# A change to a kernel

A Trainium2 kernel in Tile for eight cores. Each change is traced through the code before it is run; then its result is given, and at the end why.

## The inputs

From the reference program:

~~~python
D_MODEL = 1024
BATCH = 1
SEQ = 512
DEPTH = 1
D_MIX = D_MODEL
D_HGRN = D_MIX // 2
HGRN_HEAD_DIM = 128
HGRN_HEADS = D_HGRN // HGRN_HEAD_DIM
HGRN_CHUNK = 64
D_ATTN = D_MIX - D_HGRN
ATTN_HEAD_DIM = 64
ATTN_HEADS = D_ATTN // ATTN_HEAD_DIM
DILATED_PATTERNS = ((128, 1), (512, 4), (2048, 16))
D_IN_PROJ = 4 * D_HGRN + 3 * D_ATTN
N_EXPERTS = 32
TOP_K = 4
D_EXPERT = D_MODEL
SWIGLU_ALPHA = 1.702
SWIGLU_LIMIT = 7.0
MOE_BLOCK = 128
NORM_EPS = 1e-6
kernel_name = 'hymba_hgrn2_dilated_moe_block'
_drawn_inputs = setup_float32
def setup_float32(seed: int = 0) -> dict:
    key = jax.random.key(0)
    ks = jax.random.split(key, 16)
    f32 = jnp.float32
    nrm = lambda k, shape, scale: jax.random.normal(k, shape, f32) * scale
    return {
        'x': jax.random.normal(ks[0], (BATCH, SEQ, D_MODEL), f32),
        'norm1_g': 1.0 + nrm(ks[1], (DEPTH, D_MODEL), 0.02),
        'w_in': nrm(ks[2], (DEPTH, D_MODEL, D_IN_PROJ), D_MODEL ** -0.5),
        'hgrn_lb_logits': nrm(ks[3], (DEPTH + 1, D_HGRN), 0.5),
        'hgrn_norm_g': 1.0 + nrm(ks[4], (DEPTH, D_HGRN), 0.02),
        'attn_norm_g': 1.0 + nrm(ks[5], (DEPTH, D_ATTN), 0.02),
        'w_out': nrm(ks[6], (DEPTH, D_MIX, D_MODEL), D_MIX ** -0.5),
        'norm2_g': 1.0 + nrm(ks[7], (DEPTH, D_MODEL), 0.02),
        'router_w': nrm(ks[8], (DEPTH, D_MODEL, N_EXPERTS), D_MODEL ** -0.5),
        'router_b': nrm(ks[9], (DEPTH, N_EXPERTS), 0.01),
        'w_up': nrm(ks[10], (DEPTH, N_EXPERTS, D_MODEL, 2 * D_EXPERT), D_MODEL ** -0.5),
        'b_up': nrm(ks[11], (DEPTH, N_EXPERTS, 2 * D_EXPERT), 0.01),
        'w_down': nrm(ks[12], (DEPTH, N_EXPERTS, D_EXPERT, D_MODEL), D_EXPERT ** -0.5),
        'b_down': nrm(ks[13], (DEPTH, N_EXPERTS, D_MODEL), 0.01),
        'final_norm_g': 1.0 + nrm(ks[14], (D_MODEL,), 0.02),
    }
def setup_float32(seed=0):
    import zlib
    import numpy as np
    out = dict(_drawn_inputs(seed))
    spreads = {}
    factors = {'hgrn_norm_g': 3.163, 'b_up': 8.0, 'b_down': 8.0, 'final_norm_g': 2.872}
    for name, (base, spread) in spreads.items():
        noise = np.random.default_rng([zlib.crc32(name.encode()), seed]).standard_normal(out[name].shape)
        drawn = base * np.exp(spread * noise) if base else spread * noise
        out[name] = __import__('jax').numpy.asarray(drawn.astype(out[name].dtype))
    for name, factor in factors.items():
        out[name] = (out[name] * factor).astype(out[name].dtype)
    return out
def setup_inputs():
    return {k: jnp.asarray(v).astype(jnp.bfloat16) for k, v in setup_float32(0).items()}
~~~

## The kernel

This version passes the check below.

~~~python
import numpy as np
import ml_dtypes
import concourse.bass as bass
import concourse.tile as tile
from concourse import mybir
F32 = mybir.dt.float32
BF16 = mybir.dt.bfloat16
F16 = mybir.dt.float16
U8 = mybir.dt.uint8
I32 = mybir.dt.int32
ALU = mybir.AluOpType
ACTF = mybir.ActivationFunctionType
AX = mybir.AxisListType
NP_BF16 = ml_dtypes.bfloat16
EPS = 1e-6
CAP = 64
LOG_FLOOR = float(np.exp(-10.0))
P = 128
GROUPS = [list(range(8))]
def input_shard_spec():
    s8 = ("core_a", "core_b", "hbm")
    return {
        "w_up": (None, s8, None, None),
        "b_up": (None, s8, None),
        "w_down": (None, s8, None, None),
    }
def _consts():
    q = np.arange(P)[:, None]
    k = np.arange(P)[None, :]
    def mult(off):
        d = q - k + off
        c = ((d >= 0) & (d <= 128)).astype(np.uint8)
        c += (d >= 0) & (d % 4 == 0)
        c += (d >= 0) & (d % 16 == 0)
        return c
    codes = np.concatenate([mult(256), mult(128), mult(0)], axis=1)
    ustrict = (q < k).astype(NP_BF16)
    iota1 = np.tile(np.where(np.arange(P) < CAP, np.arange(1, P + 1), -9984)[None, :], (P, 1)).astype(NP_BF16)
    ident = np.eye(P).astype(NP_BF16)
    return np.concatenate([ident, ustrict, iota1], axis=1), codes
def kernel(tc, ins, outs):
    nc = tc.nc
    out = outs[0]
    V, S, G, T, SP = nc.vector, nc.scalar, nc.gpsimd, nc.tensor, nc.sync
    cb_np, cc_np = _consts()
    cb_d = nc.inline_tensor(cb_np, name="cb")
    cc_d = nc.inline_tensor(cc_np, name="cc")
    x_d = ins["x"][0]
    w_in_d = ins["w_in"][0]
    pid = nc.partition_id()
    import contextlib
    with contextlib.ExitStack() as es, nc.allow_non_contiguous_dma("small strided loads"), nc.allow_low_precision("16-bit pipeline"):
        wpool = es.enter_context(tc.sbuf_pool(name="wexp", bufs=2))
        cpool = es.enter_context(tc.sbuf_pool(name="const", bufs=1))
        ppool = es.enter_context(tc.psum_pool(name="psum", bufs=1))
        wox = contextlib.ExitStack()
        wopool = wox.enter_context(tc.sbuf_pool(name="wo", bufs=1, side="right"))
        mix = contextlib.ExitStack()
        def ps(tag, shape, dt=F32, bufs=2):
            return ppool.tile(shape, dt, name=tag, tag=tag, bufs=bufs)
        S.preload_act_table_set("natural_log_exp_and_others")
        zw = cpool.tile([P, 128], BF16, name="zw")
        V.memset(zw[:], 0.0)
        cb = cpool.tile([P, 384], BF16, name="cbt")
        ident = cb[:, 0:128]
        ustrict = cb[:, 128:256]
        iota1 = cb[:, 256:384]
        onesb = cpool.tile([P, P], BF16, name="onesb")
        ones = onesb[:]
        V.memset(ones, 1.0)
        sel = cpool.tile([P, 4, 64], BF16, name="sel")
        identf = cpool.tile([P, P], F32, name="identf")
        identh = cpool.tile([P, P], F16, name="identh")
        xrT = cpool.tile([P, 8, 64], BF16, name="xrT")
        grow = cpool.tile([16, P], BF16, name="grow")
        gcol = cpool.tile([P, 16], F32, name="gcol")
        gcatf = gcol[:, 0:8]
        g2f = gcol[:, 8:16]
        rw = cpool.tile([P, 8, 32], BF16, name="rw")
        rwf = cpool.tile([P, 8, 32], F32, name="rwf")
        rbb = cpool.tile([64, 32], BF16, name="rbb")
        bdn = cpool.tile([32, 1024], BF16, name="bdn")
        bur = cpool.tile([32, 256], BF16, name="bur")
        bu = cpool.tile([P, 2, 32], F32, name="bu")
        x1 = cpool.tile([64, 1024], F32, name="x1")
        eps = cpool.tile([P, 1], F32, name="eps")
        mhalf = cpool.tile([P, 1], F32, name="mhalf")
        V.memset(eps[:], EPS)
        G.memset(mhalf[:], -0.5)
        def rsqrt_act(o, i, tmp):
            S.activation(tmp, i, ACTF.Ln, bias=eps[0 : i.shape[0], :])
            return S.activation(o, tmp, ACTF.Exp, scale=-0.5)
        def rsqrt(o, i):
            G.tensor_scalar(o, i, EPS, None, ALU.add)
            G.tensor_tensor(o, o, mhalf[0 : o.shape[0], :], ALU.pow)
        mpool = mix.enter_context(tc.sbuf_pool(name="mix", bufs=1))
        xt = mpool.tile([P, 4, 1024], BF16, name="xt")
        w_in = mpool.tile([P, 8, 576], BF16, name="w_in")
        w_inh = w_in[:].bitcast(F16)
        cf = mpool.tile([P, 512], F32, name="cft")
        cu = mpool.tile([P, 512], U8, name="cut")
        codes = mpool.tile([P, 384], U8, name="codes")
        g1 = mpool.tile([8, P], BF16, name="g1")
        lbl = mpool.tile([P, 2], BF16, name="lbl")
        w_out = wopool.tile([P, 8, 1024], BF16, name="w_out")
        S.dma_start(out=cb[:, 0:128], in_=cb_d[:, 0:128])
        S.dma_start(out=g1[:], in_=ins["norm1_g"][0].rearrange("(k p) -> k p", p=P))
        for c in range(4):
            SP.dma_start(out=xt[:, c, :], in_=x_d[c * 128 : (c + 1) * 128, :])
        head = pid // 2
        offs = [(512 + head * 128, 0, 128), (head * 128, 128, 128), (2048 + pid * 64, 256, 64), (2560 + pid * 64, 320, 64),
                (1024 + pid * 64, 384, 64), (3072 + pid * 64, 448, 64), (1536 + pid * 64, 512, 64)]
        w_in_v = w_in_d.rearrange("(k p) c -> p k c", p=P)
        for off, o, n in offs:
            SP.dma_start(out=w_in[:, :, o : o + n], in_=w_in_v[:, :, bass.ds(off, n)])
        G.dma_start(out=lbl[:], in_=ins["hgrn_lb_logits"][:, :].rearrange("l c -> c l")[bass.ds(head * 128, 128), :])
        G.dma_start(out=codes[:], in_=cc_d[:, :])
        G.dma_start(out=grow[0:4, :], in_=ins["hgrn_norm_g"][0].rearrange("(k p) -> k p", p=P))
        G.dma_start(out=grow[4:8, :], in_=ins["attn_norm_g"][0].rearrange("(k p) -> k p", p=P))
        G.dma_start(out=grow[8:16, :], in_=ins["norm2_g"][0].rearrange("(k p) -> k p", p=P))
        G.dma_start(out=cb[:, 128:384], in_=cb_d[:, 128:384])
        wov = ins["w_out"][0].rearrange("(k p) c -> p k c", p=P)
        for k in range(0, 8, 4):
            SP.dma_start(out=w_out[:, k : k + 4, :], in_=wov[:, k : k + 4, :])
        SP.dma_start(out=rw[:], in_=ins["router_w"][0].rearrange("(k p) c -> p k c", p=P))
        SP.dma_start(out=rbb[:], in_=ins["router_b"][:, :].broadcast_to([64, 32]))
        SP.dma_start(out=bdn[:], in_=ins["b_down"][0])
        SP.dma_start(out=bur[:], in_=ins["b_up"][0].rearrange("e (m c) -> (e m) c", m=8))
        wu, wd, wq, gates = [], [], [], []
        def alloc_expert(pu, pd_):
            wu.append(pu.tile([P, 8, 8, 256], BF16, name="wu", tag="wu"))
            wd.append(pd_.tile([P, 8, 1024], BF16, name="wd", tag="wd"))
        alloc_expert(wpool, wpool)
        alloc_expert(wpool, wpool)
        order_dep = mybir.DependencyInfo(mybir.DependencyClass.NoSync, mybir.DependencyReason.DATA)
        sync_dep = mybir.DependencyInfo(mybir.DependencyClass.Sync, mybir.DependencyReason.DATA)
        def wdma(o, i):
            one = SP.dma_start(out=o, in_=i)
            if len(wq) >= 3:
                tc.add_manual_dep(one.ins, wq[-3].ins.name, sync_dep, reason="weight stream depth")
            if wq:
                tc.add_manual_dep(one.ins, wq[-1].ins.name, order_dep, reason="weight stream order")
            for n, after in gates:
                if len(wq) == n:
                    tc.add_manual_dep(one.ins, after.ins.name, sync_dep, reason="exchange first")
            wq.append(one)
        def load_up(e):
            uv = ins["w_up"][0, e].rearrange("(k p) c -> p k c", p=P)
            for j in range(8):
                for k in (0, 4) if (e, j) == (1, 3) else (0,):
                    n = 4 if (e, j) == (1, 3) else 8
                    wdma(wu[e][:, j, k : k + n, :], uv[:, k : k + n, j * 256 : (j + 1) * 256])
        def load_down(e):
            dv = ins["w_down"][0, e].rearrange("(k p) c -> p k c", p=P)
            for k, n in ((0, 2), (2, 1), (3, 1), (4, 2), (6, 2)) if e == 0 else ((0, 2), (2, 2), (4, 2), (6, 2)):
                wdma(wd[e][:, k : k + n, :], dv[:, k : k + n, :])
        def load_expert(e):
            load_up(e)
            load_down(e)
        def warm(n, after=None):
            pw = ps("mm", [P, 512], bufs=4)
            with contextlib.ExitStack() as st:
                if after is not None:
                    st.enter_context(tc.issue_after(after.ins))
                for _ in range(n):
                    one = T.matmul(pw[:], zw[:], zw[:].unsqueeze(1).broadcast_to([P, 4, 128]), start=True, stop=True)
            return one
        ssq = mpool.tile([P, 4], F32, name="ssq")
        r1 = mpool.tile([P, 4], F32, name="r1")
        lnt = mpool.tile([P, 4], F32, name="lnt")
        junk = mpool.tile([P, 1024], BF16, name="junk")
        g1f = mpool.tile([P, 8], F32, name="g1f")
        onesf = mpool.tile([P, P], F32, name="onesf")
        xT = mpool.tile([P, 8, 512], BF16, name="xT")
        V.memset(onesf[:], 1.0)
        V.tensor_copy(identf[:], ident)
        V.tensor_copy(identh[:], ident)
        pt = ps("tp", [P, 1024], BF16)
        T.transpose(pt[:, 0:8], g1[:], ident[0:8, 0:8])
        V.tensor_copy(g1f[:], pt[:, 0:8])
        warm(7)
        for c in range(4):
            S.activation(junk[:], xt[:, c, :], ACTF.Square, scale=1.0 / 32, accum_out=ssq[:, c : c + 1])
            pt = ps("tp", [P, 1024], BF16)
            for k in range(8):
                last_t = T.transpose(pt[:, k * 128 : (k + 1) * 128], xt[:, c, k * 128 : (k + 1) * 128], ident)
            warm(2 if c < 3 else 3, last_t)
            (S.copy if c == 3 else V.tensor_copy)(xT[:, :, c * 128 : (c + 1) * 128], pt[:].rearrange("p (k t) -> p k t", k=8))
        rsqrt_act(r1[:], ssq[:], lnt[:])
        def scale_w(eng, o, n):
            eng.tensor_tensor(w_inh[:, :, o : o + n], w_in[:, :, o : o + n], g1f[:].unsqueeze(2).broadcast_to([P, 8, n]), ALU.mult)
        G.tensor_tensor(w_inh[:, 0:4, 0:128], w_in[:, 0:4, 0:128], g1f[:, 0:4].unsqueeze(2).broadcast_to([P, 4, 128]), ALU.mult)
        V.tensor_tensor(w_inh[:, 4:8, 0:128], w_in[:, 4:8, 0:128], g1f[:, 4:8].unsqueeze(2).broadcast_to([P, 4, 128]), ALU.mult)
        scale_w(G, 128, 128)
        scale_w(G, 256, 128)
        scale_w(G, 384, 192)
        def proj(o):
            p_ = ps("mm", [P, 512], bufs=4)
            for k in range(8):
                T.matmul(p_[:], w_inh[:, k, o : o + 128], xT[:, k, :], start=k == 0, stop=k == 7)
            return p_
        lb = mpool.tile([P, 4], F32, name="lb")
        G.tensor_tensor(lb[:, 3:4], lbl[:, 1:2], lbl[:, 0:1], ALU.subtract)
        S.activation(lb[:, 3:4], lb[:, 3:4], ACTF.Exp)
        V.tensor_scalar(lb[:, 3:4], lb[:, 3:4], 1.0, None, ALU.add)
        V.reciprocal(lb[:, 0:1], lb[:, 3:4])
        V.tensor_scalar(lb[:, 1:2], lb[:, 0:1], -1.0, 1.0, ALU.mult, ALU.add)
        V.tensor_scalar(lb[:, 2:3], lb[:, 0:1], -1.0, None, ALU.add)
        lbf = mpool.tile([P, 1], F32, name="lbf")
        V.tensor_scalar(lbf[:], lb[:, 0:1], LOG_FLOOR, None, ALU.max)
        pf = proj(0)
        prb = ps("y", [P, 512])
        for c in range(4):
            dg = mpool.tile([P, P], F32, name="dg", tag="dg", bufs=2)
            V.tensor_scalar(dg[:], identf[:], r1[:, c : c + 1], None, ALU.mult)
            T.matmul(prb[:, c * 128 : (c + 1) * 128], onesf[:], dg[:], start=True, stop=True)
        rB = mpool.tile([P, 512], F32, name="rB")
        S.copy(rB[:], prb[:])
        sig = mpool.tile([P, 512], F32, name="sig")
        lf = mpool.tile([P, 512], F32, name="lf")
        bb = mpool.tile([P, 512], F32, name="bb")
        sig0 = V.tensor_tensor(sig[:], pf[:], rB[:], ALU.mult)
        S.activation(sig[:], sig[:], ACTF.Exp, scale=-1.0)
        S.activation(sig[:], sig[:], ACTF.Ln, bias=onesf[:, 0:1])
        S.activation(sig[:], sig[:], ACTF.Exp, scale=-1.0)
        lf0 = S.activation(lf[:], sig[:], ACTF.Ln, scale=lb[:, 1:2], bias=lbf[:])
        scan = V.tensor_tensor_scan(bb[:], onesf[:, 0:1].broadcast_to([P, 512]), lf[:], 0.0, ALU.mult, ALU.add)
        ksb = mpool.tile([P, 512], F16, name="ksb")
        G.tensor_scalar(ksb[:], sig[:], lb[:, 2:3], lb[:, 1:2], ALU.mult, ALU.add)
        pq = proj(128)
        qsb = mpool.tile([P, 512], F16, name="qsb")
        with tc.issue_after(lf0.ins):
            S.copy(qsb[:], pq[:])
        pa = proj(256)
        aq = mpool.tile([64, 512], F16, name="aq")
        ak = mpool.tile([64, 512], F16, name="ak")
        dd = mpool.tile([P, 512], F32, name="dd", tag="dd0")
        bv = bb[:].rearrange("p (n b) -> p n b", n=32)
        dd16 = V.tensor_tensor(dd[:].rearrange("p (n b) -> p n b", n=32), bv, bv[:, :, 7:8].broadcast_to([P, 32, 16]), ALU.subtract)
        with tc.issue_after(dd16.ins):
            V.tensor_tensor(aq[:], pa[0:64, :], rB[0:64, :], ALU.mult)
            V.tensor_tensor(ak[:], pa[64:128, :], rB[64:128, :], ALU.mult)
        vav = mpool.tile([P, 4, 128], F16, name="vav")
        gr = mpool.tile([P, 4, 64], F32, name="gr")
        sg = mpool.tile([P, 4, 64], F32, name="sg")
        for c2 in range(2):
            p_ = ps("mm", [P, 2, 256], bufs=4)
            for c in range(2):
                for k in range(8):
                    t0 = (c2 * 2 + c) * 128
                    T.matmul(p_[:, c, 0:192], xT[:, k, t0 : t0 + 128], w_inh[:, k, 384:576], start=k == 0, stop=k == 7)
            rb2 = r1[:, c2 * 2 : c2 * 2 + 2].unsqueeze(2)
            for c in range(2):
                with tc.issue_after(lf0.ins):
                    S.activation(vav[:, c2 * 2 + c, :], p_[:, c, 0:128], ACTF.Copy, scale=r1[:, c2 * 2 + c : c2 * 2 + c + 1])
            with tc.issue_after(dd16.ins):
                V.tensor_tensor(gr[:, c2 * 2 : c2 * 2 + 2, :], p_[:, :, 128:192], rb2.broadcast_to([P, 2, 64]), ALU.mult)
        S.activation(sg[:], gr[:], ACTF.Exp, scale=-1.0)
        S.activation(sg[:], sg[:], ACTF.Ln, bias=onesf[:, 0:1])
        S.activation(sg[:], sg[:], ACTF.Exp, scale=-1.0)
        G.tensor_tensor(sg[:], sg[:], gr[:], ALU.mult)
        G.tensor_tensor(sg[:], sg[:], r1[:].unsqueeze(2).broadcast_to([P, 4, 64]), ALU.mult)
        rq = mpool.tile([P, 4], F32, name="rq")
        G.tensor_scalar(rq[:], r1[:], 128.0**-0.5, None, ALU.mult)
        lnm = mpool.tile([P, 512], F32, name="lnm")
        with tc.issue_after(sig0.ins):
            V.tensor_scalar(cf[:, 128:512], codes[:], 0.0, -1e9, ALU.is_equal, ALU.mult)
            V.tensor_scalar(lnm[:, 0:384], codes[:], 1.0, None, ALU.max)
        with tc.issue_after(lf0.ins):
            S.activation(lnm[:, 0:384], lnm[:, 0:384], ACTF.Ln)
        with tc.issue_after(scan.ins):
            V.scalar_tensor_tensor(cf[:, 128:512], lnm[:, 0:384], 8.0, cf[:, 128:512], ALU.mult, ALU.add)
            V.tensor_copy(cf[:, 0:128], cf[:, 128:256])
        G.tensor_tensor(cu[:, 0:128], ustrict, ident, ALU.add)
        G.tensor_copy(cu[:, 128:512].rearrange("p (n k) -> p n k", n=3), cu[:, 0:128].unsqueeze(1).broadcast_to([P, 3, 128]))
        mx = mpool.tile([P, 4], F32, name="mx")
        rs = mpool.tile([P, 4], F32, name="rs")
        pao = ps("y", [P, 512])
        def attend(i):
            n = (i + 1) * 128
            pS = ps("mm", [P, 512], bufs=4)
            T.matmul(pS[:, 0:n], aq[:, i * 128 : (i + 1) * 128], ak[:, 0:n], start=True, stop=True)
            sb_ = mpool.tile([P, 512], F32, name="sS", tag="sS", bufs=2)
            V.tensor_tensor_reduce(sb_[:, 0:n], pS[:, 0:n], cf[:, 512 - n : 512], -0.125, 1e30, ALU.add, ALU.min, mx[:, i : i + 1])
            pb = mpool.tile([P, 512], F16, name="pb", tag="pb", bufs=2)
            S.activation(pb[:, 0:n], sb_[:, 0:n], ACTF.Exp, scale=-1.0, bias=mx[:, i : i + 1], accum_out=rs[:, i : i + 1])
            pt = ps("tp", [P, 512], F16)
            for j in range(i + 1):
                T.transpose(pt[:, j * 128 : (j + 1) * 128], pb[:, j * 128 : (j + 1) * 128], identh[:])
            pbT = mpool.tile([P, 512], F16, name="pbT", tag="pbT", bufs=2)
            V.tensor_copy(pbT[:, 0:n], pt[:, 0:n])
            for j in range(i + 1):
                T.matmul(pao[:, i * 64 : (i + 1) * 64], pbT[:, j * 128 : (j + 1) * 128], vav[:, j, 64:128], start=j == 0, stop=j == i)
        eq = mpool.tile([P, 512], F32, name="eq")
        ek = mpool.tile([P, 512], F32, name="ek")
        S.activation(eq[:], dd[:], ACTF.Exp)
        S.activation(ek[:], dd[:], ACTF.Exp, scale=-1.0)
        G.tensor_tensor(eq[:], eq[:], qsb[:], ALU.mult)
        V.tensor_tensor(ek[:], ek[:], ksb[:], ALU.mult)
        lv = {}
        nb = mpool.tile([P, 1], F32, name="nb")
        for B in (256, 128, 64, 32, 16):
            n = 512 // (2 * B)
            dd = mpool.tile([P, 512], F32, name="dd", tag="dd", bufs=2)
            pp = mpool.tile([P, 512], F16, name=f"pp{B}")
            v4 = lambda t: t[:].rearrange("p (n h b) -> p n h b", n=n, h=2)
            bv, dv, pv_, qv, kv = v4(bb), v4(dd), v4(pp), v4(qsb), v4(ksb)
            cc = bv[:, :, 0, B - 1 : B].broadcast_to([P, n, B])
            if B == 256:
                V.tensor_scalar(nb[:], bb[:, 255:256], -1.0, None, ALU.mult)
                S.activation(pp[:, 0:256], bb[:, 0:256], ACTF.Exp, scale=-1.0, bias=bb[:, 255:256])
                S.activation(pp[:, 256:512], bb[:, 256:512], ACTF.Exp, bias=nb[:])
            else:
                E = G if B in (32, 16) else V
                E.tensor_tensor(dv[:, :, 0, :], cc, bv[:, :, 0, :], ALU.subtract)
                E.tensor_tensor(dv[:, :, 1, :], bv[:, :, 1, :], cc, ALU.subtract)
                S.activation(pp[:], dd[:], ACTF.Exp)
            V.tensor_tensor(pv_[:, :, 0, :], kv[:, :, 0, :], pv_[:, :, 0, :], ALU.mult)
            V.tensor_tensor(pv_[:, :, 1, :], qv[:, :, 1, :], pv_[:, :, 1, :], ALU.mult)
            lv[B] = pp
            if B in (128, 64, 32, 16):
                attend({128: 0, 64: 1, 32: 2, 16: 3}[B])
        pay = mpool.tile([P, 4, 132], F16, name="pay")
        V.reciprocal(rs[:], rs[:])
        rs8 = mpool.tile([P, 4], F32, name="rs8")
        V.tensor_scalar(rs8[:], rs[:], 0.125, None, ALU.mult)
        sa = mpool.tile([P, 4], F32, name="sa")
        for i in range(4):
            S.activation(junk[:, 0:64], pao[:, i * 64 : (i + 1) * 64], ACTF.Square, scale=rs8[:, i : i + 1], accum_out=sa[:, i : i + 1])
        rsqrt_act(sa[:], sa[:], lnt[:])
        V.tensor_tensor(sa[:], sa[:], rs[:], ALU.mult)
        V.tensor_tensor(pay[:, :, 64:128], pao[:, 0:256].rearrange("p (c v) -> p c v", c=4), sa[:].unsqueeze(2).broadcast_to([P, 4, 64]), ALU.mult)
        xT_own = xT[:].rearrange("p k (t s j) -> p k t s j", t=4, s=8)[:, :, :, bass.ds(pid, 1), :].rearrange("p k t s j -> p k t (s j)")
        G.tensor_copy(xrT[:].rearrange("p k (t j) -> p k t j", t=4), xT_own)
        pd = ps("mm", [P, 512], bufs=4)
        po1 = ps("mm", [P, 512], bufs=4)
        po2 = ps("mm", [P, 512], bufs=4)
        for c in range(2):
            T.matmul(po1[:, c * 256 : (c + 1) * 256], lv[256][:, c * 128 : (c + 1) * 128], lv[256][:, 256:512], start=True, stop=True)
        T.matmul(po2[:, 0:128], lv[128][:, 0:128], lv[128][:, 128:256], start=True, stop=True)
        T.matmul(po2[:, 128:256], lv[128][:, 256:384], lv[128][:, 384:512], start=True, stop=True)
        for c in range(4):
            T.matmul(pd[:, c * 128 : (c + 1) * 128], ek[:, c * 128 : (c + 1) * 128], eq[:, c * 128 : (c + 1) * 128], start=True, stop=True)
        for B in (64, 32, 16):
            for g in range(512 // (2 * B)):
                s0 = g * 2 * B
                c, r = s0 // 128, s0 % 128
                T.matmul(pd[r : r + B, s0 + B : s0 + 2 * B], lv[B][:, s0 : s0 + B], lv[B][:, s0 + B : s0 + 2 * B], start=True, stop=True)
        Ad = mpool.tile([P, 512], F16, name="Ad")
        A1 = mpool.tile([P, 512], F16, name="A1")
        A2 = mpool.tile([P, 256], F16, name="A2")
        G.memset(Ad[:], 0.0)
        V.copy_predicated(Ad[:], cu[:], pd[:])
        S.copy(A1[:], po1[:])
        S.copy(A2[:], po2[:, 0:256])
        payb = pay[:, :, 128:132].bitcast(BF16)
        rss = mpool.tile([P, 4], F32, name="rss")
        G.memset(pay[:, :, 130:132], 0.0)
        pho = ps("y", [P, 512])
        blk = {
            (0, 0): Ad[:, 0:128], (1, 1): Ad[:, 128:256], (2, 2): Ad[:, 256:384], (3, 3): Ad[:, 384:512],
            (0, 1): A2[:, 0:128], (2, 3): A2[:, 128:256],
            (0, 2): A1[:, 0:128], (0, 3): A1[:, 128:256], (1, 2): A1[:, 256:384], (1, 3): A1[:, 384:512],
        }
        for i in range(4):
            for s in range(i + 1):
                last_t = T.matmul(pho[:, i * 64 : (i + 1) * 64], blk[(s, i)], vav[:, s, 0:64], start=s == 0, stop=s == i)
        for i in range(4):
            S.activation(junk[:, 0:64], pho[:, i * 64 : (i + 1) * 64], ACTF.Square, scale=rq[:, i : i + 1], accum_out=rss[:, i : i + 1])
        V.tensor_tensor(pay[:, :, 0:64], pho[:, 0:256].rearrange("p (c v) -> p c v", c=4), sg[:], ALU.mult)
        V.tensor_copy(payb[:, :, 0], rss[:])
        pay_done = V.tensor_tensor(payb[:, :, 1], rss[:], payb[:, :, 0], ALU.subtract)
        pt = ps("tp", [P, 1024], BF16)
        with tc.issue_after(last_t.ins):
            T.transpose(pt[:, 0:16], grow[:], ident[0:16, 0:16])
        V.tensor_copy(gcol[:], pt[:, 0:16])
        warm(9, last_t)
        orx = cpool.tile([64, 8, 132], F16, name="orx")
        with tc.collective(replica_groups=GROUPS, shared_outs=[orx[:]], sems=1) as cc_:
            (rv,) = cc_.sems
            inc = cc_.remote_dma_broadcast_einops(orx[:], pay[:], remote_sem=rv, rearrange="R (S j) t c -> S (t j) R c")
            cc_.wait_inc(rv, inc, acquire=[orx[:]])
        mix.close()
        epool = es.enter_context(tc.sbuf_pool(name="moe", bufs=1, reuse_waits="tile"))
        wu.append(epool.tile([P, 8, 8, 256], BF16, name="wu2"))
        mpool = epool
        G.tensor_tensor(rwf[:], rw[:], g2f.unsqueeze(2).broadcast_to([P, 8, 32]), ALU.mult)
        rh = cpool.tile([64, 4], F32, name="rh")
        rl = cpool.tile([64, 4], F32, name="rl")
        orb = orx[:, :, 128:132].bitcast(BF16)
        V.tensor_reduce(rh[:], orb[:, :, 0:2].rearrange("p (h t) o -> p h t o", t=2), AX.XY, ALU.add)
        rsqrt_act(rh[:], rh[:], rl[:])
        on = epool.tile([64, 512], F16, name="on", tag="tt")
        for h in range(4):
            V.tensor_scalar(on[:, h * 128 : (h + 1) * 128].rearrange("p (t v) -> p t v", t=2), orx[:, 2 * h : 2 * h + 2, 0:64], rh[:, h : h + 1], None, ALU.mult)
        onT = epool.tile([P, 8, 64], F16, name="onT")
        oa = epool.tile([64, 512], F16, name="oa", tag="sgm")
        V.tensor_copy(oa[:].rearrange("p (r v) -> p r v", r=8), orx[:, :, 64:128])
        for hf, src in ((1, oa), (0, on)):
            pt = ps("tp", [P, 512], F16)
            for k in range(4):
                T.transpose(pt[:, k * 64 : (k + 1) * 64], src[:, k * 128 : (k + 1) * 128], identh[0:64, 0:64])
            V.tensor_tensor(onT[:, hf * 4 : hf * 4 + 4, :], pt[:, 0:256].rearrange("p (k t) -> p k t", k=4), gcatf[:, hf * 4 : hf * 4 + 4].unsqueeze(2).broadcast_to([P, 4, 64]), ALU.mult)
        s2 = cpool.tile([64, 4], F32, name="s2")
        x1T = epool.tile([P, 8, 64], F32, name="x1T", tag="x1T")
        x1h = epool.tile([P, 8, 64], F16, name="x1h")
        x1q = epool.tile([P, 8, 64], BF16, name="x1q", tag="x1q")
        pl = ps("y", [P, 512])
        pss = ps("y", [P, 512])
        pt = ps("tp", [64, 1024], F16)
        for g in range(2):
            py = ps("mm", [P, 512], bufs=4)
            for m in range(4):
                for i, k in enumerate((4, 5, 6, 7, 0, 1, 2, 3)):
                    T.matmul(py[:, m * 64 : (m + 1) * 64], w_out[:, k, (g * 4 + m) * 128 : (g * 4 + m + 1) * 128], onT[:, k, :], start=i == 0, stop=i == 7)
            ks = slice(g * 4, g * 4 + 4)
            V.tensor_tensor(x1T[:, ks, :], py[:, 0:256].rearrange("p (k t) -> p k t", k=4), xrT[:, ks, :], ALU.add)
            S.activation(x1q[:, ks, :], x1T[:, ks, :], ACTF.Square)
            V.tensor_tensor(x1h[:, ks, :], x1T[:, ks, :], g2f[:, ks].unsqueeze(2).broadcast_to([P, 4, 64]), ALU.mult)
        for g in range(2):
            for k in range(g * 4, g * 4 + 4):
                last_r = T.matmul(pl[0:64, 0:32], x1T[:, k, :], rwf[:, k, :], start=k == 0, stop=k == 7)
            for k in range(g * 4, g * 4 + 4):
                T.matmul(pss[0:64, 0:1], x1q[:, k, :], ones[:, 0:1], start=k == 0, stop=k == 7)
            for k in range(g * 4, g * 4 + 4):
                T.transpose(pt[:, k * 128 : (k + 1) * 128], x1h[:, k, :], identh[:])
        S.activation(s2[:, 3:4], pss[0:64, 0:1], ACTF.Ln, scale=1.0 / 1024, bias=eps[0:64, :])
        S.activation(s2[:, 2:3], s2[:, 3:4], ACTF.Exp, scale=-0.5)
        hall = [epool.tile([P, 4, 512], F16, name=f"hall{i}") for i in range(2)]
        h2p = [epool.tile([64, 512], F16, name=f"h2p{i}") for i in range(2)]
        V.tensor_scalar(h2p[0][:], pt[:, 0:512], s2[:, 2:3], None, ALU.mult)
        S.activation(h2p[1][:], pt[:, 512:1024], ACTF.Copy, scale=s2[:, 2:3])
        gall = epool.tile([P, 4, 32], F16, name="gall")
        with tc.collective(replica_groups=GROUPS, shared_outs=[hall[0][:], gall[:], hall[1][:]], sems=3) as cc_:
            rv, rg, rw_ = cc_.sems
            spread = "R (t j) d -> S (R j) t d"
            inc = cc_.remote_dma_broadcast_einops(hall[0][:], h2p[0][:], remote_sem=rv, repeat=spread, sizes={"t": 4})
            lg = epool.tile([64, 32], F32, name="lg")
            V.scalar_tensor_tensor(lg[:], pl[0:64, 0:32], s2[:, 2:3], rbb[:], ALU.mult, ALU.add)
            t8 = cpool.tile([64, 8], F32, name="t8")
            V.max(t8[:], lg[:])
            nm = cpool.tile([64, 4], F32, name="nm")
            V.tensor_scalar(nm[:, 0:1], t8[:, 0:1], -1.0, None, ALU.mult)
            ex = epool.tile([64, 32], F32, name="ex")
            ex_done = S.activation(ex[:], lg[:], ACTF.Exp, bias=nm[:, 0:1])
            gt = epool.tile([64, 32], F32, name="gt")
            V.scalar_tensor_tensor(gt[:], lg[:], t8[:, 3:4], ex[:], ALU.is_ge, ALU.mult, accum_out=nm[:, 1:2])
            V.reciprocal(nm[:, 2:3], nm[:, 1:2])
            gth = cpool.tile([64, 32], F16, name="gth")
            gates_done = V.tensor_scalar(gth[:], gt[:], nm[:, 2:3], None, ALU.mult)
            ing = cc_.remote_dma_broadcast_einops(gall[:], gth[:], remote_sem=rg, repeat=spread, sizes={"t": 4})
            inw = cc_.remote_dma_broadcast_einops(hall[1][:], h2p[1][:], remote_sem=rw_, repeat=spread, sizes={"t": 4})
            cc_.wait_inc(rg, ing, acquire=[gall[:]])
            cc_.wait_inc(rv, inc, acquire=[hall[0][:]])
            cc_.wait_inc(rw_, inw, acquire=[hall[1][:]])
        wox.close()
        rpool = es.enter_context(tc.sbuf_pool(name="wd2", bufs=1, side="right", reuse_waits="tile"))
        wd.append(rpool.tile([P, 8, 1024], BF16, name="wd2"))
        gates += [(10, pay_done), (17, gates_done)]
        for e in range(3):
            load_expert(e)
        alloc_expert(wpool, wpool)
        tc.keep_in_program_order(S.preload_act_table_set("sigmoid_and_others"))
        gbT = mpool.tile([32, 64], F16, name="gbT")
        pt = ps("tp", [P, 512], F16)
        T.transpose(pt[0:32, 0:64], gth[:], identh[0:64, 0:64])
        V.tensor_copy(gbT[:], pt[0:32, 0:64])
        for hf in range(2):
            py = ps("mm", [P, 512], bufs=4)
            with tc.issue_after(last_r.ins):
                for k in range(4):
                    T.matmul(py[0:64, k * 128 : (k + 1) * 128], x1T[:, hf * 4 + k, :], identf[:], start=k == 0, stop=False)
            T.matmul(py[0:64, :], gbT[:], bdn[:, hf * 512 : (hf + 1) * 512], start=False, stop=True)
            with tc.issue_after(ex_done.ins):
                S.copy(x1[:, hf * 512 : (hf + 1) * 512], py[0:64, :])
        pt = ps("tp", [P, 512], BF16)
        for pr_ in range(2):
            T.transpose(pt[:, pr_ * 32 : pr_ * 32 + 32], bur[:].rearrange("p (j t) -> p t j", t=2)[:, pr_, :], ident[0:32, 0:32])
        V.tensor_copy(bu[:], pt[:, 0:64].rearrange("p (t m) -> p t m", t=2))
        big = wpool.tile([P, 8, 4, 512], BF16, name="big", tag="wu")
        fgb = epool.tile([P, 256], BF16, name="fgb")
        def load_fgb(hf):
            one = SP.dma_start(out=fgb[hf * 32 : (hf + 1) * 32, :], in_=ins["final_norm_g"][hf * 256 : (hf + 1) * 256].unsqueeze(0).broadcast_to([32, 256]))
            tc.add_manual_dep(one.ins, wq[-1].ins.name, order_dep, reason="after the weight stream")
        x1hl = x1[:].bitcast(BF16).rearrange("p (d i) -> p i d", i=2)
        G.tensor_tensor(x1hl[:, 0, :], x1[:], x1hl[:, 1, :], ALU.subtract)
        s16 = epool.tile([P, 16], BF16, name="s16")
        V.tensor_reduce(s16[:], ident.rearrange("p (b j) -> p j b", j=16), AX.X, ALU.add)
        G.memset(sel[:], 0.0)
        for t in range(4):
            G.tensor_copy(sel[:, t, t * 16 : (t + 1) * 16], s16[:])
        fold = epool.tile([P, P], F32, name="fold")
        G.tensor_tensor(fold[:, 0:64], identf[:, 0:64], identf[:, 64:128], ALU.add)
        G.tensor_tensor(fold[:, 64:96], fold[:, 0:32], fold[:, 32:64], ALU.add)
        for q in (0, 1, 3):
            G.tensor_copy(fold[:, q * 32 : (q + 1) * 32], fold[:, 64:96])
        gsl = gall[:, :, bass.ds(pid * 4, 4)]
        mk = epool.tile([P, 4, 4], BF16, name="mk")
        V.tensor_scalar(mk[:], gsl, 0.0, None, ALU.is_gt)
        pc_ = ps("y", [P, 512])
        pp_ = ps("y", [P, 512])
        for c in range(4):
            T.matmul(pc_[:, 0:4], ones, mk[:, c, :], start=c == 0, stop=c == 3)
        for c in range(4):
            for d in range(c):
                T.matmul(pp_[:, c * 4 : c * 4 + 4], ones, mk[:, d, :], start=d == 0, stop=False)
            T.matmul(pp_[:, c * 4 : c * 4 + 4], ustrict, mk[:, c, :], start=c == 0, stop=True)
        cnt = epool.tile([P, 5], I32, name="cnt")
        V.tensor_scalar(cnt[:, 0:4], pc_[:, 0:4], 1.0, float(CAP), ALU.max, ALU.min)
        pos = epool.tile([P, 4, 4], F32, name="pos")
        V.scalar_tensor_tensor(pos[:].rearrange("p c e -> p (c e)"), pp_[:, 0:16], 1.0, mk[:].rearrange("p c e -> p (c e)"), ALU.add, ALU.mult)
        Ss = epool.tile([P, 4, 4, 128], BF16, name="Ss", tag="Ss")
        def select(e):
            for c in range(4):
                one = V.tensor_scalar(Ss[:, c, e, :], iota1, pos[:, c, e : e + 1], None, ALU.is_equal)
            return one
        placed = select(0)
        gsp = epool.tile([P, 4, 4], F16, name="gsp")
        over = epool.tile([P, 1], F32, name="over")
        with tc.issue_after(placed.ins):
            V.tensor_copy(gsp[:], gsl)
            V.tensor_reduce(over[:], pc_[:, 0:4], AX.X, ALU.max)
            V.tensor_scalar(cnt[:, 4:5], over[:], float(CAP), None, ALU.is_gt)
        why = "clamped to 1..128 on the vector engine"
        ET = mybir.EngineType
        engs = (ET.PE, ET.Activation, ET.DVE)
        _, nv = nc.values_load_multi_w_load_instructions(cnt[0:1, 0:4], engines=engs, min_val=1, max_val=CAP, skip_runtime_bounds_check_because=why)
        _, (over1,) = nc.values_load_multi_w_load_instructions(cnt[0:1, 4:5], engines=engs + (ET.SP,), min_val=0, max_val=1, skip_runtime_bounds_check_because="a comparison's result")
        shp = {}
        for eng in (T, S, V):
            regs = [eng.shape_register(e) for e in range(4)]
            one = eng.move_shape(regs, [[(1, nv[e])] for e in range(4)])
            shp[eng] = (regs, one)
        blocks = [[eng.shape_register(4 + e) for e in range(4)] for eng in (S, V)]
        shp4 = [eng.move_shape(b_, [[(1, nv[e]), (128, 4)] for e in range(4)]) for eng, b_ in zip((S, V), blocks)]
        def dyn(eng, e, ap):
            return ap.shape_from_register(shp[eng][0][e])
        XT = []
        def gather(e):
            XT.append(epool.tile([P, 8, 128], BF16, name="XT", tag="XT", bufs=2))
            for kh in range(2):
                pg = ps("mm", [P, 512], bufs=4)
                for k in range(4):
                    for c in range(4):
                        T.matmul(dyn(T, e, pg[:, k * 128 : (k + 1) * 128]), hall[kh][:, c, k * 128 : (k + 1) * 128], dyn(T, e, Ss[:, c, e, :]), start=c == 0, stop=c == 3)
                src = pg[:].rearrange("p (k s) -> p k s", k=4).shape_from_register(blocks[kh][e])
                dst = XT[e][:, kh * 4 : kh * 4 + 4, :].shape_from_register(blocks[kh][e])
                if kh == 0:
                    S.activation(dst, src, ACTF.Copy)
                else:
                    one = V.tensor_copy(dst, src)
            return one
        hold = [tc.issue_after(one.ins) for _, one in shp.values()] + [tc.issue_after(one.ins) for one in shp4]
        for h_ in hold:
            es.enter_context(h_)
        with tc.issue_after(gather(0).ins):
            for e in range(1, 4):
                select(e)
        pgs = ps("y", [P, 512])
        gs = epool.tile([P, 4], F32, name="gs")
        STt = epool.tile([P, 4, 512], BF16, name="STt")
        for e in range(4):
            for c in range(4):
                T.matmul(pgs[:, e : e + 1], Ss[:, c, e, :], gsp[:, c, e : e + 1], start=c == 0, stop=c == 3)
            pt = ps("tp", [P, 512], BF16)
            for c in range(4):
                T.transpose(pt[:, c * 128 : (c + 1) * 128], Ss[:, c, e, :], ident)
            S.copy(STt[:, e, :], pt[:])
        V.tensor_copy(gs[:], pgs[:, 0:4])
        ggs = [epool.tile([P, 4, 128], BF16, name=f"gg{i}") for i in range(2)]
        lls = [epool.tile([P, 4, 128], BF16, name=f"ll{i}") for i in range(2)]
        for t_ in ggs + lls:
            G.memset(t_[:], 0.0)
        Ysb = epool.tile([P, 4, 1024], BF16, name="Ysb")
        pre = [big[:, 6, :, :], big[:, 7, :, :]]
        def early(i):
            hf, c = divmod(i, 4)
            py = ps("mm", [P, 512], bufs=4)
            for e in range(3):
                T.matmul(py[:], STt[:, e, c * 128 : (c + 1) * 128], Ysb[:, e, hf * 512 : (hf + 1) * 512], start=e == 0, stop=e == 2)
            if i % 2 == 0:
                V.tensor_copy(pre[hf][:, c, :], py[:])
            else:
                S.copy(pre[hf][:, c, :], py[:])
        def spill():
            bu_ = big[:, 2:6, :, :].rearrange("p m b c -> p m (b c)").rearrange("p m (k c) -> p m k c", k=8)
            w_ = bu_.rearrange("p m k (j t) -> p k m t j", t=2)
            wdx = wpool.tile([P, 8, 1024], BF16, name="wd", tag="wd")
            gsx = epool.tile([P, 1], F32, name="gsx")
            xt_ = epool.tile([P, 8, 128], BF16, name="XT", tag="XT", bufs=2)
            stx = epool.tile([P, 512], BF16, name="x1q", tag="x1q")
            hid = epool.tile([P, 8, 128], BF16, name="hid", tag="hid", bufs=2)
            tmp = [epool.tile([P, 4, 128], BF16, name=n_, tag=n_) for n_ in ("sgm", "tt")]
            for _ in range(-(-512 // CAP) - 1):
                V.tensor_scalar(pos[:], pos[:], -float(CAP), None, ALU.add)
                for e in range(4):
                    uv = ins["w_up"][0, e].rearrange("(k p) c -> p k c", p=P)
                    dv = ins["w_down"][0, e].rearrange("(k p) c -> p k c", p=P)
                    S.dma_start(out=wdx[:], in_=dv)
                    for c in range(4):
                        V.tensor_scalar(Ss[:, c, 0, :], iota1, pos[:, c, e : e + 1], None, ALU.is_equal)
                    for kh in range(2):
                        pg = ps("mm", [P, 512], bufs=4)
                        for k in range(4):
                            for c in range(4):
                                T.matmul(pg[:, k * 128 : (k + 1) * 128], hall[kh][:, c, k * 128 : (k + 1) * 128], Ss[:, c, 0, :], start=c == 0, stop=c == 3)
                        V.tensor_copy(xt_[:, kh * 4 : kh * 4 + 4, :], pg[:].rearrange("p (k s) -> p k s", k=4))
                    pgx = ps("y", [P, 512])
                    pt = ps("mm", [P, 512], BF16, bufs=4)
                    for c in range(4):
                        T.matmul(pgx[:, 0:1], Ss[:, c, 0, :], gsp[:, c, e : e + 1], start=c == 0, stop=c == 3)
                        T.transpose(pt[:, c * 128 : (c + 1) * 128], Ss[:, c, 0, :], ident)
                    V.tensor_copy(gsx[:], pgx[:, 0:1])
                    V.tensor_copy(stx[:], pt[:])
                    for mg in range(2):
                        pgl = ps("mm", [P, 512], bufs=4)
                        pli = ps("mm", [P, 512], bufs=4)
                        for m in range(4):
                            j = (mg * 4 + m) * 256
                            S.dma_start(out=bu_[:, m, :, :], in_=uv[:, :, j : j + 256])
                        for m in range(4):
                            col = e * 8 + mg * 4 + m
                            ms = slice(m * 128, (m + 1) * 128)
                            for t_, pt_ in ((0, pgl), (1, pli)):
                                for k in range(8):
                                    T.matmul(pt_[:, ms], w_[:, k, m, t_, :], xt_[:, k, :], start=k == 0, stop=k == 7)
                            V.tensor_scalar(ggs[0][:, m, :], pgl[:, ms], bu[:, 0, col : col + 1], 7.0, ALU.add, ALU.min)
                            V.tensor_scalar(lls[0][:, m, :], pli[:, ms], bu[:, 1, col : col + 1], 7.0, ALU.add, ALU.min)
                        swiglu(ggs[0], lls[0], hid[:, mg * 4 : (mg + 1) * 4, :], tmp)
                    for hf in range(2):
                        py = ps("y", [P, 512])
                        for m in range(8):
                            T.matmul(py[:], hid[:, m, :], wdx[:, m, hf * 512 : (hf + 1) * 512], start=m == 0, stop=m == 7)
                        V.tensor_scalar(Ysb[:, 3, hf * 512 : (hf + 1) * 512], py[:], gsx[:], None, ALU.mult)
                    for hf in range(2):
                        for c in range(4):
                            py = ps("mm", [P, 512], bufs=4)
                            T.matmul(py[:], stx[:, c * 128 : (c + 1) * 128], Ysb[:, 3, hf * 512 : (hf + 1) * 512], start=True, stop=True)
                            V.tensor_tensor(pre[hf][:, c, :], py[:], pre[hf][:, c, :], ALU.add)
        def swiglu(gg, ll, o, tmp=None):
            sgm, tt = tmp or [epool.tile([P, 4, 128], BF16, name=n_, tag=n_) for n_ in ("sgm", "tt")]
            S.activation(sgm[:], gg[:], ACTF.Sigmoid, scale=1.702)
            V.tensor_scalar(tt[:], ll[:], -7.0, 7.0, ALU.max, ALU.min)
            V.scalar_tensor_tensor(tt[:], tt[:], 1.0, gg[:], ALU.add, ALU.mult)
            V.tensor_tensor(o, tt[:], sgm[:], ALU.mult)
        def residual(a):
            for q in range(4):
                for i in range(2):
                    T.matmul(px[a][q * 32 : (q + 1) * 32, 0:256], ident[0:64, a * 32 : (a + 1) * 32], x1hl[:, i, q * 256 : (q + 1) * 256], start=i == 0, stop=False)
        yT = epool.tile([P, 8, 128], BF16, name="yT", tag="x1T")
        G.memset(yT[:], 0.0)
        def down_t(e, hid, pyt, mg):
            for m in range(mg * 4, mg * 4 + 4):
                for d in range(8):
                    T.matmul(dyn(T, e, pyt[d // 4][:, d % 4 * 128 : (d % 4 + 1) * 128]), wd[e][:, m, d * 128 : (d + 1) * 128], dyn(T, e, hid[:, m, :]), start=m == 0 and d % 4 == 0, stop=m == 7 and d % 4 == 3)
            for h in range(2) if mg else ():
                S.activation(yT[:, h * 4 : h * 4 + 4, :].shape_from_register(blocks[0][e]), pyt[h][:].rearrange("p (b s) -> p b s", b=4).shape_from_register(blocks[0][e]), ACTF.Copy)
        def rows(e):
            pt = ps("tp", [P, 1024], BF16)
            for d in range(8):
                T.transpose(pt[:, d * 128 : (d + 1) * 128], yT[:, d, :], ident)
            V.tensor_scalar(Ysb[:, e, 0:512], pt[:, 0:512], gs[:, e : e + 1], None, ALU.mult)
            S.activation(Ysb[:, e, 512:1024], pt[:, 512:1024], ACTF.Copy, scale=gs[:, e : e + 1])
        def down(e, hid, late):
            pys = [ps("y", [P, 512]) for _ in range(2)]
            for m in range(8):
                for hf in range(2):
                    T.matmul(pys[hf][:], hid[:, m, :], wd[e][:, m, hf * 512 : (hf + 1) * 512], start=m == 0, stop=m == 7)
                if m % 2 and m // 2 < len(late):
                    early(late[m // 2])
                if e == 3 and m % 4 == 3:
                    residual(m // 4)
            V.tensor_scalar(Ysb[:, e, 0:512], pys[0][:], gs[:, e : e + 1], None, ALU.mult)
            S.activation(Ysb[:, e, 512:1024], pys[1][:], ACTF.Copy, scale=gs[:, e : e + 1])
        half = lambda i: big[:, i, :, :].rearrange("p (t b) d -> p t (b d)", b=2)
        ysb = [half(4), half(5)]
        yrx = [half(0), half(1)]
        def combine(a):
            for t in range(2):
                c = a * 2 + t
                for hf in range(2):
                    cols = slice(hf * 512, (hf + 1) * 512)
                    py = ps("mm", [P, 512], bufs=4)
                    T.matmul(py[:], STt[:, 3, c * 128 : (c + 1) * 128], Ysb[:, 3, cols], start=True, stop=hf == 0)
                    if hf == 0:
                        V.tensor_tensor(ysb[a][:, t, cols], py[:], pre[hf][:, c, :], ALU.add)
                    else:
                        T.matmul(py[:], identh[:], pre[hf][:, c, :], start=False, stop=True)
                        S.copy(ysb[a][:, t, cols], py[:])
        for e in range(4):
            if e == 1:
                load_expert(3)
                for q in range(4):
                    load_fgb(q)
            uv = wu[e][:].rearrange("p m k (j t) -> p k m t j", t=2)
            hid = epool.tile([P, 8, 128], BF16, name="hid", tag="hid", bufs=2)
            for mg in range(2):
                pgl = ps("mm", [P, 512], bufs=4)
                pli = ps("mm", [P, 512], bufs=4)
                for m in range(4):
                    if e > 0 and mg == 0 and m == 1:
                        rows(e - 1)
                    if e == 3 and mg * 4 + m > 0:
                        early(mg * 4 + m - 1)
                    for t_, pt_ in ((0, pgl), (1, pli)):
                        for k in range(8):
                            T.matmul(dyn(T, e, pt_[:, m * 128 : (m + 1) * 128]), uv[:, k, mg * 4 + m, t_, :], dyn(T, e, XT[e][:, k, :]), start=k == 0, stop=k == 7)
                gg, ll = ggs[mg], lls[mg]
                for m in range(4):
                    col = e * 8 + mg * 4 + m
                    V.tensor_scalar(dyn(V, e, gg[:, m, :]), dyn(V, e, pgl[:, m * 128 : (m + 1) * 128]), bu[:, 0, col : col + 1], 7.0, ALU.add, ALU.min)
                    S.activation(dyn(S, e, ll[:, m, :]), dyn(S, e, pli[:, m * 128 : (m + 1) * 128]), ACTF.Identity, bias=bu[:, 1, col : col + 1])
                swiglu(gg, ll, hid[:, mg * 4 : (mg + 1) * 4, :])
            if e < 3:
                gather(e + 1)
                pyt = [ps("y", [P, 512]) for _ in range(2)]
                down_t(e, hid, pyt, 0)
                down_t(e, hid, pyt, 1)
            else:
                px = [ps("tp", [P, 512]) for _ in range(2)]
                early(7)
                for arm in tc.Switch({en: over1 for en in engs + (ET.SP,)}, 2):
                    if arm == 1:
                        spill()
                    tc.keep_in_program_order(S.preload_act_table_set("natural_log_exp_and_others"))
                    down(e, hid, ())
                    combine(0)
                    combine(1)
        s3 = epool.tile([P, 8], F32, name="s3")
        jk = epool.tile([P, 256], BF16, name="jk", tag="x1q")
        of = [epool.tile([P, 256], BF16, name=f"of{a}", tag=g_) for a, g_ in enumerate(("x1T", "Ss"))]
        fin = [big[:, 2 + a, :, :].rearrange("p u (v d) -> p (u v) d", v=2) for a in range(2)]
        with tc.collective(replica_groups=GROUPS, shared_outs=yrx + fin, sems=4) as cc_:
            incs, sums = [], []
            for a in range(2):
                incs.append(cc_.remote_dma_broadcast_einops(yrx[a], ysb[a], remote_sem=cc_.sems[a], rearrange="R (S j) t d -> S (R j) t d"))
            for a in range(2):
                cc_.wait_inc(cc_.sems[a], incs[a], acquire=[yrx[a]])
                for q in range(4):
                    for t in range(2):
                        last_s = T.matmul(px[a][q * 32 : (q + 1) * 32, 0:256], sel[:, a * 2 + t, a * 32 : (a + 1) * 32], yrx[a][:, t, q * 256 : (q + 1) * 256], start=False, stop=t == 1)
            for a in range(2):
                with tc.issue_after(scaled.ins) if a else contextlib.nullcontext():
                    S.activation(jk[:], px[a][:, 0:256], ACTF.Square, scale=1.0 / 32, accum_out=s3[:, a * 4 : a * 4 + 1])
                pq_ = ps("y", [P, 512])
                with tc.issue_after(last_s.ins):
                    T.matmul(pq_[:, 0:1], fold[:], s3[:, a * 4 : a * 4 + 1], start=True, stop=True)
                scaled = rsqrt_act(s3[:, a * 4 + 1 : a * 4 + 2], pq_[:, 0:1], s3[:, a * 4 + 2 : a * 4 + 3])
                V.scalar_tensor_tensor(of[a][:], px[a][:, 0:256], s3[:, a * 4 + 1 : a * 4 + 2], fgb[:], ALU.mult, ALU.mult)
            for a in range(2):
                incs.append(cc_.remote_dma_broadcast_einops(fin[a], of[a][:], remote_sem=cc_.sems[2 + a], repeat="R (q t j) d -> S (R j) (q t) d", sizes={"q": 4, "t": 2}))
            for a in range(2):
                cc_.wait_inc(cc_.sems[2 + a], incs[2 + a], acquire=[fin[a]])
        for a in range(2):
            SP.dma_start(out=out[0].rearrange("(t p) (q d) -> p q t d", p=P, q=4)[:, :, a * 2 : a * 2 + 2, :], in_=fin[a].rearrange("p (q t) d -> p q t d", q=4))
~~~

## The check

Each version is built for the chip and then run in the instruction-level simulator with its race detector on. The run must end, and the outputs must be finite and agree with the reference within bounds. A version can fail by a data race, a semaphore race, a deadlock, NaN or inf, wrong values, a read of memory that it has not written, or a refusal by the build. The simulator fills memory that was never written with NaN and refuses most reads of bytes that still belong to an earlier tile. Tile gives a tile its slot at its first write; tiles of one tag take their slots in the order in which the code first writes them, while other ready work may be reordered; a deadlock over slots is found when the kernel is built. The race detector takes semaphore waits and drains, with what follows from them, as order. Queue order serves between TensorE's matmuls and transposes, except in the row-tile case below; on another engine it does not order a compute instruction's write after an earlier compute instruction's read, whatever the distance. It also counts as data races, when nothing orders them, two engines on one PSUM bank and 32-partition quadrant, reads included; two matmuls from different row tiles of one tiling mode into one bank and quadrant; and two Pool instructions in which different Q7 cores both read or both write the same 16 partitions, the cores being counted from each operand's start partition. A wait on an engine's compute instruction covers its earlier compute instructions. Most reads of SBUF or PSUM bytes last written under another tensor's name are refused, padding included.

## Change 1, to the kernel above

~~~diff
--- before.py
+++ after.py
@@ -3,6 +3,7 @@
 import concourse.bass as bass
 import concourse.tile as tile
 from concourse import mybir
+from concourse.libnrt import PhysicalAddress, get_dma_mask_from_physical, logical_to_physical_core_id
 F32 = mybir.dt.float32
 BF16 = mybir.dt.bfloat16
 F16 = mybir.dt.float16
@@ -13,10 +14,18 @@
 AX = mybir.AxisListType
 NP_BF16 = ml_dtypes.bfloat16
 EPS = 1e-6
-CAP = 64
+CAP = 128
 LOG_FLOOR = float(np.exp(-10.0))
 P = 128
 GROUPS = [list(range(8))]
+LANES = 4
+def to_rank0(arm):
+    phys = logical_to_physical_core_id(arm.logical - arm.logical % 8, arm.node_id_4)
+    mask = get_dma_mask_from_physical(arm.pa.phys, phys)
+    lanes = [1 << b for b in range(16) if mask >> b & 1][:LANES]
+    assert len(lanes) == LANES
+    pa = PhysicalAddress.from_phys(phys)
+    return {"pid": pa.pnc, "routing_id": pa.rid, "dma_engine_mask": sum(lanes)}
 def input_shard_spec():
     s8 = ("core_a", "core_b", "hbm")
     return {
@@ -747,9 +756,16 @@
                     T.matmul(pq_[:, 0:1], fold[:], s3[:, a * 4 : a * 4 + 1], start=True, stop=True)
                 scaled = rsqrt_act(s3[:, a * 4 + 1 : a * 4 + 2], pq_[:, 0:1], s3[:, a * 4 + 2 : a * 4 + 3])
                 V.scalar_tensor_tensor(of[a][:], px[a][:, 0:256], s3[:, a * 4 + 1 : a * 4 + 2], fgb[:], ALU.mult, ALU.mult)
-            for a in range(2):
-                incs.append(cc_.remote_dma_broadcast_einops(fin[a], of[a][:], remote_sem=cc_.sems[2 + a], repeat="R (q t j) d -> S (R j) (q t) d", sizes={"q": 4, "t": 2}))
-            for a in range(2):
-                cc_.wait_inc(cc_.sems[2 + a], incs[2 + a], acquire=[fin[a]])
+            for arm in tc.SwitchCoreId([ET.Pool], n=256):
+                rank = arm.logical % 8
+                for a in range(2):
+                    cc_.remote_dma(fin[a][:, rank, :], of[a][:], remote_sem=cc_.sems[2 + a], **to_rank0(arm))
+                if rank == 0:
+                    for a in range(2):
+                        cc_.wait_inc(cc_.sems[2 + a], 8 * LANES, acquire=[fin[a]])
         for a in range(2):
-            SP.dma_start(out=out[0].rearrange("(t p) (q d) -> p q t d", p=P, q=4)[:, :, a * 2 : a * 2 + 2, :], in_=fin[a].rearrange("p (q t) d -> p q t d", q=4))
+            for q in range(4):
+                dst = out[0, a * 256 : (a + 1) * 256, q * 256 : (q + 1) * 256].rearrange("(t s j) d -> t j s d", t=2, s=8)
+                for t in range(2):
+                    p0 = q * 32 + t * 16
+                    (SP if t == 0 else S).dma_start(out=dst[t], in_=fin[a][p0 : p0 + 16, :, :])
~~~

### Trace

1. The hunks, in order.
 - New import from `concourse.libnrt`; no buffer.
 - `CAP` 64 to 128: touches `iota1`, the clamp in `cnt[:, 0:4]`, `cnt[:, 4:5]`, `max_val` of the loaded registers, and the trip count and step in `spill`.
 - `LANES = 4` and `to_rank0`: destination core, routing id, DMA engine mask.
 - Final exchange: two broadcasts and two waits give way to `tc.SwitchCoreId([ET.Pool], n=256)` with two `remote_dma` calls per arm into `fin[a][:, rank, :]`, and waits only where `rank == 0`. Semaphores `cc_.sems[2]` and `[3]`.
 - Output: two SP DMAs become sixteen, on SP and ACT, from 16-partition slices of `fin[a]`.

2. CAP in the constants. `np.where(np.arange(P) < 128, np.arange(1, 129), -9984)` is now 1..128 everywhere. Are these exact in bf16? Integers up to 256 are, so yes. `pos` is float32 and holds rank plus one, or 0 for a token not chosen; 0 matches no entry. For a count of 70, columns 0..69 of `Ss` are one-hot and 70..127 zero. For a count of 130, positions 129 and 130 match nothing and are left to `spill`.

3. CAP in the dynamic shapes. `cnt` is clamped to 1..128 and `nv[e]` follows. The widest access is `pg[:, k * 128 : (k + 1) * 128]` with 128 columns, and `blocks` uses `(1, nv), (128, 4)`, reaching element 3*128+127 = 511 of a 512-column tile. The destination slices of `XT`, `gg`, `ll`, `yT` and `hid` are all 128 wide. No access runs over, and no tile grows, so no space sum changes.

4. Could columns beyond `nv` be read unwritten? `gg` and `ll` are zeroed by `G.memset(t_[:], 0.0)`, `swiglu` writes all 128 columns of `hid`, and `yT` is zeroed. `XT` is read through `dyn` at the width it was written. Expert 3's `down` uses all of `hid`; for unused slots `gs` is zero, from zero columns of `Ss`, and `STt` rows are zero as well. These values are finite.

5. `spill`. Trips: -(-512 // 128) - 1 = 3, covering positions 129..512 with `pos` lowered by 128 each trip. That is complete. The branch is taken only where an owned expert has more than 128 tokens; the mean is 512*4/32 = 64. So the branch that writes `bu_ = big[:, 2:6, :, :]` is now taken more rarely than with 64. This matters for who writes those bytes.

6. Destination layout on rank 0. `fin[a]` is `big[:, 2 + a, :, :]` viewed as [128, 8, 256]; `fin[a][:, rank, :]` is [128, 256], as is `of[a]`. Partition is q*32 + t*16 + j, from the residual quarter q and the two token groups. The output DMA takes partitions p0 = q*32 + t*16 up to p0+16 with all eight ranks s. The target `dst[t]` is row a*256 + t*128 + s*16 + j, columns q*256 onward. The earlier layout gave row (a*2+t)*128 + R*16 + j, the same. First trip a=0, q=0, t=0: partitions 0..15, rows s*16+j, columns 0..255. Middle a=0, q=2, t=1: partitions 80..95, rows 128 + s*16 + j, columns 512..767. Last a=1, q=3, t=1: partitions 112..127, rows 384 + s*16 + j, columns 768..1023. The values on rank 0 are placed rightly. Shapes agree: [16, 8, 256] on both sides.

7. Semaphore count on rank 0. Eight senders, rank 0 included, each send once per `a`. If each of the four lanes posts one increment, the total is 8*4 = 32 = `8 * LANES`. The Trainium skill describes a +1 from each participating engine for local DMAs; how `remote_dma` counts with a mask is not printed, but the count is consistent. The two halves have separate semaphores, so increments of one cannot meet the other's wait.

8. Could a remote write reach rank 0's `fin` too early, while `spill` there uses `big[:, 2:6]`? A sender's `of[a]` depends on `yrx[a]`, whose wait needs every rank's `ysb[a]`, rank 0's included. Rank 0 sends that after its Switch. The earlier tile's use of those bytes is covered by `shared_outs=yrx + fin` on the same collective. This ordering holds on rank 0.

9. Engines and masks. The switch is on Pool, which also issues the remote DMAs; SBUF to SBUF is legal and PSUM is not touched. SP and ACT may both issue the output DMAs. The mask assertion depends on functions not printed.

10. Who writes `fin` on ranks 1..7? The removed lines broadcast to every rank (`-> S (R j) (q t) d`), so each core's `fin` was filled and each waited. Now every arm targets `logical - logical % 8`, which is rank 0 only. On rank 3, nothing in the collective writes `fin[0]` or `fin[1]`, and neither wait runs.

11. Does rank 3 still read them? The output loops stand after the switch and the collective, outside any `rank == 0` test: `(SP if t == 0 else S).dma_start(out=dst[t], in_=fin[a][p0 : p0 + 16, :, :])` is traced for all cores. So rank 3 reads `big[:, 2]` and `big[:, 3]`.

12. What do those bytes hold? Tag `wu` in `wpool` has two slots. Written in order: `wu[0]`, `wu[1]`, expert 3's `wu`, then `big`. `wu[0]` and `wu[1]` take the two slots, expert 3 takes the first, `big` the second. `big` is written at indices 6, 7 (`pre`), 4, 5 (`ysb`), 0, 1 (`yrx`). Indices 2 and 3 are written only by `spill` or by the remote gather. Without a spill on rank 3, they still hold `wu[1]`, loaded under another name. A read of such bytes is refused.

13. Could spill cover every non-zero rank? It would need an expert above 128 tokens, twice the mean, on all seven cores. That is implausible with these inputs, so step 12 does not close by that route. Whether the builder treats `shared_outs` as filled on every rank is not printed; the source lines show no writer.

14. Weighing. Rank 0's path, CAP and the output mapping hold. The fault met first is the unguarded read of `fin` on ranks 1..7, whose bytes belong to expert 1's weights. It does not depend on the schedule. The forecast is a refused read of another tile's data; the doubt that remains is how the non-zero ranks' views are treated.

Verdict before the run: it reads memory that it has not written, or goes out of bounds (chance of passing: 36 in 100).

### Result

The version read memory that it had not written, or went out of bounds.

~~~text
concourse.bass_interp.WorkerFailure: Worker process crashed during simulation: 2 (exit code 1), 3 (exit code 1), 4 (exit code 1), 5 (exit code 1), 6 (exit code 1), 7 (exit code 1), 8 (exit code 1)
Worker 2 raised RuntimeError: Attempt to read data for sbuf tensor big_821 (id: 122) accessed memory that's potentially conflicting with
- wu_174 (line 140, id: 34)
(The other workers' errors are in this exception's `raised`, and on stderr.)
~~~

## Trying a fix

Steps 10 to 12 found it: the refused reader is `big_821`, the earlier owner `wu_174` from line 140. Workers 2 to 8, likely ranks 1 to 7, failed. The output loops must run only where `rank == 0` receives `fin`; a second core switch after the collective supplies that.

~~~diff
--- before.py
+++ after.py
@@ -764,8 +764,10 @@
                     for a in range(2):
                         cc_.wait_inc(cc_.sems[2 + a], 8 * LANES, acquire=[fin[a]])
-        for a in range(2):
-            for q in range(4):
-                dst = out[0, a * 256 : (a + 1) * 256, q * 256 : (q + 1) * 256].rearrange("(t s j) d -> t j s d", t=2, s=8)
-                for t in range(2):
-                    p0 = q * 32 + t * 16
-                    (SP if t == 0 else S).dma_start(out=dst[t], in_=fin[a][p0 : p0 + 16, :, :])
+        for arm in tc.SwitchCoreId([ET.SP, ET.Activation], n=256):
+            if arm.logical % 8 == 0:
+                for a in range(2):
+                    for q in range(4):
+                        dst = out[0, a * 256 : (a + 1) * 256, q * 256 : (q + 1) * 256].rearrange("(t s j) d -> t j s d", t=2, s=8)
+                        for t in range(2):
+                            p0 = q * 32 + t * 16
+                            (SP if t == 0 else S).dma_start(out=dst[t], in_=fin[a][p0 : p0 + 16, :, :])
~~~

Ranks 1 to 7 no longer read `fin`, while rank 0 still waits for 8 * `LANES` on each half before its sixteen output DMAs. No tile or count changes. The risks are empty arms on SP and ACT, an output left unwritten on the other ranks if the check reads it there, and an increment per lane that differs from one. The change itself aims only at rank 0, so a pass is the likelier end. Chance of passing: 75 in 100.

The patched version was refused by the build.

~~~text
(TensorTensor: I-387)Source Kernel "test_kernel:timed_kernel"File "kernel.py",line 283 [ERROR] [NCC_EBIR028] Integer TensorTensor operation add requires matching dtypes for all operands, got in0=bfloat16 in1=bfloat16 out=uint8 - All operands of an integer TensorTensor operation on Pool must have the same dtype. Shift operations are the exception where in1 (shift amount) must be uint32.
~~~

### A second try, on top of the first

The result now names the build's operand rule, not `big_821`. The first fault most likely is gone and another shows, though the build comes before the simulator, so no run has shown the first one gone. The message gives a Pool integer TensorTensor add, `in0=bfloat16 in1=bfloat16 out=uint8`, at line 283. Only one printed line fits: `G.tensor_tensor(cu[:, 0:128], ustrict, ident, ALU.add)`, since `cb` is `BF16` and `cu` is `U8`. No change touched it, and the starting kernel holds it too; why it passed there is not shown. The repair can keep one dtype in the Pool add and use a separate cast. Columns 512 to 639 of `junk` are `BF16` and idle after the four squares, so they can hold the mask, and a Vector copy can convert it into all four blocks of `cu`. No other printed Pool add has an integer output.

~~~diff
--- before.py
+++ after.py
@@ -281,6 +281,6 @@
             V.scalar_tensor_tensor(cf[:, 128:512], lnm[:, 0:384], 8.0, cf[:, 128:512], ALU.mult, ALU.add)
             V.tensor_copy(cf[:, 0:128], cf[:, 128:256])
-        G.tensor_tensor(cu[:, 0:128], ustrict, ident, ALU.add)
-        G.tensor_copy(cu[:, 128:512].rearrange("p (n k) -> p n k", n=3), cu[:, 0:128].unsqueeze(1).broadcast_to([P, 3, 128]))
+        G.tensor_tensor(junk[:, 512:640], ustrict, ident, ALU.add)
+        V.tensor_copy(cu[:].rearrange("p (n k) -> p n k", n=4), junk[:, 512:640].unsqueeze(1).broadcast_to([P, 4, 128]))
         mx = mpool.tile([P, 4], F32, name="mx")
         rs = mpool.tile([P, 4], F32, name="rs")
~~~

The Pool add now has `BF16` for both inputs and its output, so the reported rule is met, and 0 and 1 convert exactly to `U8`. Later writes of `junk` take columns 0 to 63 only, and no tile is added. What weighs against a pass is another refusal behind this one, perhaps in the core switches or the masked sends, or a fault in the exchange that the build stop left unseen. Chance of passing: 66 in 100.

The patched version passed the check.

The patch cures both faults: only rank 0 reads `fin`, and the Pool add has one dtype. The pass fits 32 increments on each half, although the patched version was not run on a chip. It does not explain why the starting kernel built with the mixed add, and no run tested the mask hunk alone. Given up is a part of Pool's mask work: the cast and copies move to Vector. Ranks 1 to 7 now leave `out` unwritten; the pass fits a check that does not need their writes, but no printed line shows which cores' `out` it reads.

## Why change 1 failed

The check refuses most reads of SBUF or PSUM bytes last written under another tensor's name, and these output DMAs' reads of `big` are among them. In the first kernel the same read was protected by the broadcast to every rank and by the `wait_inc` on every rank. After change 1 the join still pads the wait on ranks 1 to 7, so they neither hang nor receive data.

The second rule is the build's, as its own message gives it: all operands of an integer TensorTensor on Pool must have the same dtype, shifts excepted. The change did not touch the mask line.

On a chip ranks 1 to 7 would copy stale weights into their `out`; whether that spoils the result depends on whether `out` is shared or compared per core, which the code does not show.

The trace in hindsight. The forecast for change 1 was right. Steps 10 to 12 decided it.

One step is false in part. Step 10's "neither wait runs" is right only in that a `wait_inc` executes nothing in any arm, rank 0's included; on rank 3 too the reads of `fin` after the join wait for 32, a count that the join pads there.

The result bears on step 13's doubts: worker 2 was refused the read, so there no spill had covered the bytes and `shared_outs` did not count as a write. Workers 3 to 8 failed too, which fits the same cause, but their messages are not printed. Step 14's "expert 1's weights" is likely, not shown.

Step 7's count of one increment per lane and step 9's mask rested on functions not printed. The patched version keeps `CAP = 128`, `LANES = 4` and the count `8 * LANES`; that it passed fits that count, the mask and the trace's steps on `CAP`. The trace did not look at the operand dtypes of the `cu` mask, a line outside the change, at which the build stopped the first try.

To carry over. Where a broadcast to every core becomes a send to one core, check that every core that still reads the buffer still has a write that fills it; a wait padded at the join orders a read but supplies no data.
